# A change to a kernel

A Trainium2 kernel in Tile. Each change is traced through the code before it is run; then its result is given, and at the end why.

## The inputs

From the reference program:

~~~python
D_MODEL = 1024
BATCH = 1
SEQ = 1024
DEPTH = 1
DEC_BATCH = 1
DEC_SEQ = 32
PAST_LEN = 1024
CHUNK = 64
N_HEADS = 8
HEAD_DIM = 64
D_ATTN = N_HEADS * HEAD_DIM
D_CONV = D_MODEL // 2
CONV_WIDTH = 31
D_FF = ((8 * D_MODEL // 3 + 255) // 256) * 256
Q_BLOCK = 128
RMS_EPS = 1e-6
LN_EPS = 1e-5
NEG = -1e30
D_IN = 2 * D_CONV + 3 * D_ATTN + N_HEADS + 2 * D_MODEL
kernel_name = "hybrid_conformer_fox_stream_step"
_drawn_inputs = setup_inputs
def setup_inputs(seed: int = 0) -> dict:
    key = jax.random.key(seed)
    ks = jax.random.split(key, 24)
    L = DEPTH
    def nrm(k, shape, scale):
        return jax.random.normal(k, shape, jnp.float32) * scale
    return {
        "x_prompt": nrm(ks[0], (BATCH, SEQ, D_MODEL), 1.0),
        "x_sample": nrm(ks[1], (DEC_BATCH, DEC_SEQ, D_MODEL), 1.0),
        "cache_k": nrm(ks[2], (L, DEC_BATCH, PAST_LEN, N_HEADS, HEAD_DIM), 1.0),
        "cache_v": nrm(ks[3], (L, DEC_BATCH, PAST_LEN, N_HEADS, HEAD_DIM), 1.0),
        "cache_logf": jax.nn.log_sigmoid(nrm(ks[4], (L, DEC_BATCH, PAST_LEN, N_HEADS), 1.0) + 3.0),
        "state_conv": nrm(ks[5], (L, DEC_BATCH, CONV_WIDTH - 1, D_CONV), 1.0),
        "norm_mix_g": 1.0 + nrm(ks[6], (L, D_MODEL), 0.02),
        "w_in": nrm(ks[7], (L, D_MODEL, D_IN), D_MODEL ** -0.5),
        "b_f": jax.random.uniform(ks[8], (L, N_HEADS), jnp.float32, 1.0, 5.0),
        "w_dw": nrm(ks[9], (L, CONV_WIDTH, D_CONV), CONV_WIDTH ** -0.5),
        "b_dw": nrm(ks[10], (L, D_CONV), 0.02),
        "ln_g": 1.0 + nrm(ks[11], (L, D_CONV), 0.02),
        "ln_b": nrm(ks[12], (L, D_CONV), 0.02),
        "w_conv_pw": nrm(ks[13], (L, D_CONV, D_MODEL), D_CONV ** -0.5),
        "w_attn_o": nrm(ks[14], (L, D_ATTN, D_MODEL), D_ATTN ** -0.5),
        "w_out": nrm(ks[15], (L, D_MODEL, D_MODEL), D_MODEL ** -0.5),
        "norm_ffn_g": 1.0 + nrm(ks[16], (L, D_MODEL), 0.02),
        "w_gate": nrm(ks[17], (L, D_MODEL, D_FF), D_MODEL ** -0.5),
        "w_up": nrm(ks[18], (L, D_MODEL, D_FF), D_MODEL ** -0.5),
        "w_down": nrm(ks[19], (L, D_FF, D_MODEL), D_FF ** -0.5),
        "final_norm_g": 1.0 + nrm(ks[20], (D_MODEL,), 0.02),
    }
def setup_inputs(seed=0):
    import zlib
    import numpy as np
    out = dict(_drawn_inputs(seed))
    spreads = {}
    factors = {'cache_logf': 3.483,
     'b_dw': 4.112,
     'ln_g': 6.708,
     'ln_b': 8.0,
     'norm_ffn_g': 4.089,
     'final_norm_g': 2.942}
    for name, (base, spread) in spreads.items():
        noise = np.random.default_rng([zlib.crc32(name.encode()), seed]).standard_normal(out[name].shape)
        drawn = base * np.exp(spread * noise) if base else spread * noise
        out[name] = __import__('jax').numpy.asarray(drawn.astype(out[name].dtype))
    for name, factor in factors.items():
        out[name] = (out[name] * factor).astype(out[name].dtype)
    return out
~~~

## The kernel

This version passes the check below. Parts that the changes do not touch are left out, as marked.

~~~python
from collections import deque
from contextlib import ExitStack
import concourse.bass as bass
import concourse.tile as tile
from concourse import mybir
from concourse.masks import make_identity
F32 = mybir.dt.float32
FR = mybir.dt.float32r
AF = mybir.ActivationFunctionType
ALU = mybir.AluOpType
PSUM = bass.MemoryType.PSUM
DRAM = bass.MemoryType.DRAM
P = 128
NP = 1024
NS = 32
T = NP + NS
NCH = 3
CH = T // NCH
TT = (128, 128, 96)
KD = 8
H = 8
DC = 512
NFF = 22
W_Q, W_K, W_V, W_F, W_GC, W_GA = 1024, 1536, 2048, 2560, 2568, 3592
HIST = 30
FF_PARTS = (4, 5, 5, 5, 3)
CW = 264
N_A, N_B, N_D = 14, 16, 8
N_WX = 6
RMS_EPS = 1e-6
LN_EPS = 1e-5
BIG = 1e30
N_U = 24
N_C = 55
SLACK = 0.65
LOOK = 1
# ... lines 37 to 42 left out
WARM = 20
A_SUMS = {1: ((0, 0), (1, 1), ALU.add), 2: ((1, 0), (1, 1), ALU.add), 3: ((0, 0),), 4: ((1, 1),),
          5: ((0, 0), (0, 1), ALU.add), 6: ((1, 0), (0, 0), ALU.subtract), 7: ((0, 1), (1, 1), ALU.subtract)}
B_SUMS = {1: ((0, 0), (1, 1), ALU.add), 2: ((0, 0),), 3: ((0, 1), (1, 1), ALU.subtract),
# ... lines 47 to 55 stand in the diff
class Plan:
    def __init__(self, slack):
        self.pe = self.act = self.dve = 0.0
        self.s_free, self.t_free = 0.0, [0.0, 0.0]
# ... lines 60 to 75 left out
class Thread:
    def __init__(self, gen):
        self.gen, self.at, self.alive = gen, 0.0, True
    def run(self, now):
        if not self.alive or (self.at is not None and self.at > now):
            return False
        try:
            before = self.at
            self.at = next(self.gen)
            return not (before is None and self.at is None)
# ... lines 86 to 88 left out
class Stream:
# ... lines 90 to 92 left out
    def step(self):
        try:
            if self.ahead:
                with self.tc.high_priority(self.ahead):
                    next(self.gen)
            else:
                next(self.gen)
        except StopIteration:
            self.alive = False
    def tick(self):
        self.credit += self.rate
        while self.alive and self.credit >= 1.0:
            self.credit -= 1.0
            self.step()
class Builder:
    def __init__(self, ctx, tc, I, O):
        self.tc, self.nc, self.I, self.O = tc, tc.nc, I, O
        pool = lambda **kw: ctx.enter_context(tc.tile_pool(**kw))
        self.const = pool(name="const", bufs=1)
        self.sp = pool(name="small", bufs=4)
        self.dram = pool(name="scratch", bufs=1, space=DRAM)
        self.rawp = pool(name="raws", bufs=2, side="right")
        self.wtp = pool(name="weights", bufs=4, side="right")
        self.phase = ExitStack()
        pool = lambda **kw: self.phase.enter_context(tc.tile_pool(**kw))
        self.up = pool(name="units", bufs=N_U)
        self.cp = pool(name="chunks", bufs=N_C)
        self.pd = pool(name="psd", bufs=3, space=PSUM)
        self.pS = pool(name="pss", bufs=1, space=PSUM)
        self.pt = pool(name="pst", bufs=2, space=PSUM)
        self.po = pool(name="pso", bufs=1, space=PSUM)
        self.n = 0
# ... lines 125 to 129 left out
    def name(self, s):
        self.n += 1
        return f"{s}{self.n}"
    def U(self, shape, dt=F32, s="u"):
        return self.up.tile([P] + list(shape), dt, tag="u", name=self.name(s))
# ... lines 135 to 137 left out
        return self.rawp.tile([P, KD, P], F32, tag="raw", name=self.name("raw"))[:, 0:k, :]
    def w_tile(self, s, k):
        return self.wtp.tile([P, KD, P], FR, tag="w", name=self.name(s))[:, 0:k, :]
    def S(self, shape, s="s"):
        return self.sp.tile(shape, F32, tag="s" + "x".join(map(str, shape)), name=self.name(s))
    def K(self, shape, s, dt=F32):
        return self.const.tile(shape, dt, tag=s, name=s)
    def psd(self):
        return self.pd.tile([P, 512], F32, tag="d", name=self.name("pd"))
    def pss(self):
        return self.pS.tile([P, 1024], F32, tag="s", name=self.name("ps"))
    def pst(self):
        return self.pt.tile([P, 512], F32, tag="t", name=self.name("pt"))
# ... lines 151 to 161 left out
    def run_threads(self):
        while any(t.run(self.plan.pe) for t in self.threads):
            self.threads = [t for t in self.threads if t.alive]
    def drain_threads(self):
        while self.threads:
            self.run_threads()
            known = [t.at for t in self.threads if t.at is not None]
            if self.threads:
                self.plan.pe = max(self.plan.pe + 0.1, min(known, default=0.0))
    def task(self, fn, delay=2):
        self.tasks.append((self.clock + delay, fn))
    def drain_tasks(self):
        while self.tasks:
            self.tasks.popleft()[1]()
    def drain_one(self, s):
        while s.alive:
            s.step()
    def drain(self, s):
        while s.alive:
            self.tick()
    def split(self, src, hi, lo, lo_engine=None, hi_engine=None):
        nc = self.nc
        if hi_engine is None:
            nc.scalar.copy(hi, src)
        else:
            hi_engine.tensor_copy(hi, src)
        (lo_engine or nc.gpsimd).tensor_tensor(lo, src, f32(hi), ALU.subtract)
# ... lines 189 to 207 left out
        nc.scalar.activation(a, ps, AF.Identity, bias=eps_tile, scale=scale)
        nc.scalar.activation(r, ps, AF.Ln, bias=eps_tile, scale=scale)
        nc.scalar.activation(r, r, AF.Exp, scale=-0.5)
# ... lines 211 to 215 left out
        self.col, at = {}, 0
# ... lines 217 to 226 left out
    def late_loads(self):
        nc, I = self.nc, self.I
        for nm in list(self.col)[1:]:
            self.row_load(nm, nc.sync)
        self.dwr = self.U([DC], s="dwr")
        nc.sync.dma_start(self.dwr[0:31], I["w_dw"][0])
        self.st = self.U([DC], s="st")
# ... lines 234 to 240 left out
    def constants(self):
        nc, I = self.nc, self.I
        self.vec = self.K([P, self.nrows], "vec")
        self.ident = self.K([P, P], "ident")
        make_identity(nc, self.ident)
        self.ones = self.K([P, P], "ones")
# ... lines 247 to 250 left out
        self.eps_rms = self.K([P, 1], "eps_rms")
        nc.vector.memset(self.eps_rms, RMS_EPS)
        self.eps_ln = self.K([P, 1], "eps_ln")
        nc.vector.memset(self.eps_ln, LN_EPS)
        self.warm = self.S([P, 1])
        nc.scalar.activation(self.warm, self.eps_rms, AF.Sqrt)
        t = self.pso()
        for _ in range(WARM):
            self.transpose(t[:, 0:P], self.ident, P)
    def vectors(self, names):
        nc = self.nc
        t = self.pst()
        for nm in names:
            o, n = self.col[nm]
            self.transpose(t[:, o:o + n], self.rows.pop(nm)[0:n], n)
        o, e = self.col[names[0]][0], sum(self.col[names[-1]])
        nc.vector.tensor_copy(self.vec[:, o:e], t[:, o:e])
    def late_constants(self):
        nc = self.nc
        self.vectors(list(self.col)[1:])
        self.lnb2 = self.K([P, 4], "lnb2")
        at = self.col["ln_b"][0]
        nc.vector.tensor_scalar(self.lnb2, self.vec[:, at:at + 4], 0.5, None, op0=ALU.mult)
        self.wdw = self.K([P, 4, 31], "wdw")
        t = self.pst()
        for i in range(4):
            self.transpose(t[:, 31 * i:31 * i + 31], self.dwr[0:31, i * P:(i + 1) * P], 31)
        nc.vector.tensor_copy(self.wdw.rearrange("p a b -> p (a b)"), t[:, 0:124])
        self.dwr = None
        self.cus = self.U([4, HIST + NS], s="cus")
        t = self.pst()
# ... lines 282 to 285 left out
        wf = self.wf = self.U([KD, 2 * H], FR, "wf")
        nc.scalar.copy(wf[:, :, 0:H], self.wfr)
        nc.vector.tensor_tensor(wf[:, :, H:2 * H], self.wfr, f32(wf[:, :, 0:H]), ALU.subtract)
# ... lines 289 to 292 left out
    def jobs(self):
        I = self.I
        w_in = I["w_in"][0].rearrange("(k p) n -> p k n", p=P)
        L = []
        win = lambda o: L.append((w_in[:, :, o:o + P], KD))
# ... lines 298 to 303 left out
        gate = lambda s, j: win((W_GC, W_GA)[s] + P * j)
        for s, j in self.early:
            gate(s, j)
# ... lines 307 to 310 left out
        for s, j in self.late:
            gate(s, j)
        for w in (I["w_conv_pw"][0], I["w_attn_o"][0]):
            w = w.rearrange("(k p) n -> p k n", p=P)
            for j in range(8):
                L.append((w[:, :, P * j:P * j + P], 4))
        self.L = L
        self.raw, self.w = {}, {}
        self.at = 0
    def w_load(self, i, unit=False):
# ... lines 321 to 325 left out
    def w_split(self, i, unit=False, lo_engine=None, hi_engine=None):
# ... lines 327 to 340 left out
        hi, lo = w
# ... lines 342 to 362 left out
    def dense_group(self, n, rhs, evacs, before=lambda c: None):
# ... lines 364 to 378 left out
    def load_x(self, c, after=lambda r: None):
        nc, I = self.nc, self.I
        tiles = []
# ... lines 382 to 422 left out
    def x_transposed(self, c, k, xs, t=None):
# ... lines 424 to 439 left out
        hi, lo = self.C(FR, "xh"), self.C(FR, "xl")
# ... lines 441 to 449 left out
        hi, lo = self.C(FR, "xh"), self.C(FR, "xl")
        g = self.g("norm_mix_g", k)
        nc.scalar.activation(hi, t, AF.Copy, scale=g)
        raw = self.C(s="xT")
        nc.scalar.copy(raw, t)
        nc.vector.scalar_tensor_tensor(lo, raw, g, f32(hi), op0=ALU.mult, op1=ALU.subtract)
        self.xn[k, c] = (hi, lo)
        nc.sync.dma_start(self.xT[k, :, CH * c:CH * c + CH], raw)
    def first_products(self, xs):
# ... lines 459 to 467 left out
        def step(c, n=1):
# ... lines 469 to 518 left out
    def first_chunks(self, xs):
        for c in range(NCH):
# ... lines 521 to 529 left out
            if c == 1:
# ... lines 531 to 540 left out
                self.drain_one(pst)
# ... lines 542 to 549 left out
            if c == 0:
                pst = st
# ... lines 552 to 573 left out
    def prep(self, c, xs):
        for _ in self.stats[c]:
            yield
        todo = [self.x_feature(c, k, xs) for k in range(KD)]
        for k in range(KD + 3):
            for i in (k, k - 1, k - 2, k - 3):
                if 0 <= i < KD:
                    next(todo[i], None)
            if c == 1 and k in (0, 1, 3, 6):
                next(self.stats[2])
            yield
    def glu(self, t, c, ps, is_gate, scale=None):
# ... lines 586 to 624 left out
    def sample_conv(self):
        nc = self.nc
        acc = self.accs = self.C(s="accs")[:, 0:P].rearrange("p (t n) -> p t n", n=NS)
# ... lines 628 to 635 left out
    def conv(self):
        nc = self.nc
        for t in range(4):
            while not self.cu_done.get(t):
                yield
            acc = self.acc[t] = self.U([T], s="acc")
# ... lines 642 to 653 left out
        self.accs = None
        self.cu = None
    def norm_conv(self):
        nc, acc, plan = self.nc, self.acc, self.plan
        self.acc = None
        cs = lambda c: slice(CH * c, CH * c + CH)
# ... lines 660 to 693 left out
        nc.scalar.activation(r, r, AF.Exp, scale=-0.5)
# ... lines 695 to 727 left out
        nc, I = self.nc, self.I
# ... lines 729 to 741 left out
    def forget(self):
# ... lines 743 to 749 left out
        ws = self.U([9, 16 + 4 * H], s="ws")
# ... lines 751 to 764 left out
        s2 = a
# ... lines 766 to 775 left out
        for _ in range(3):
# ... lines 777 to 805 left out
    def evac_v(self, p, c, ps):
# ... lines 807 to 815 left out
        def part(s):
# ... lines 817 to 834 left out
    def evac_k(self, p, c, ps):
# ... lines 836 to 841 left out
        cs = slice(CH * c, CH * c + n)
        nc.scalar.copy(kf[:, CH * c:CH * c + CH], ps)
        for hh in range(2):
# ... lines 845 to 853 left out
        def part(s):
# ... lines 855 to 873 left out
        hi, lo = self.C(FR, "qh"), self.C(FR, "ql")
        nc.scalar.activation(hi, ps, AF.Copy, scale=-0.125)
# ... lines 876 to 888 left out
    def attention(self):
# ... lines 890 to 893 left out
        def prep(n):
            p, hh, g = items[n]
            h = 2 * p + hh
            if g == 0:
                ckb[p, hh] = self.U([NP], s="ckb")
                nc.sync.dma_start(ckb[p, hh], self.cT[0, h:h + 1, 0:NP].to_broadcast([P, NP]))
            if g % 2 == 0:
                qt[p, hh, g // 2] = self.q_load(p, hh, g // 2)
        def bias(n):
            p, hh, g = items[n]
# ... lines 904 to 910 left out
        def scores(n, b):
            p, hh, g = items[n]
# ... lines 913 to 923 left out
            mx, z = self.S([P, 1]), self.S([P, 1])
# ... lines 925 to 954 left out
        def values(n, j, pt, o):
            p, hh, g = items[n]
# ... lines 957 to 961 left out
        def finish(n, o):
            p, hh, g = items[n]
# ... lines 964 to 976 left out
        def score_thread():
            for n in range(N):
                p, hh, g = items[n]
# ... lines 980 to 1036 left out
    def sample_attention(self, u):
        nc, I = self.nc, self.I
# ... lines 1039 to 1074 left out
        s2 = self.pst()
# ... lines 1076 to 1085 left out
        nc.scalar.activation(l, l, AF.Exp, bias=m2, scale=-1.0, accum_out=z)
# ... lines 1087 to 1123 left out
    def gates(self, blocks):
        nc = self.nc
        for s, j in blocks:
            def evac(c, ps):
                x = self.C(s="gate")
                if (s, j) in self.late:
                    nc.scalar.copy(x, ps)
                else:
                    nc.scalar.activation(x, ps, AF.Sigmoid)
                nc.sync.dma_start(self.gd[s, j, :, CH * c:CH * c + CH], x)
                if (s, j) == self.late[-3] and c < 2:
                    g = self.U([T], s="g")
# ... lines 1136 to 1140 left out
    def gate_load(self, s, j, c):
        x = self.C(s="gate")
        self.nc.sync.dma_start(x, self.gd[s, j, :, CH * c:CH * c + CH])
        return x
    def conv_operand(self, c):
# ... lines 1146 to 1148 left out
        for t in range(4):
            self.cc[t, c] = self.C(FR, "cch"), self.C(FR, "ccl")
            for i, x in enumerate(self.cc[t, c]):
                nc.sync.dma_start(f32(x), self.ccd[t, i, :, CH * c:CH * c + CH])
    def mixers(self, region):
# ... lines 1154 to 1156 left out
        def gated(j):
            for i in (j, j + 1):
                if i < 8 and i not in loaded:
                    loaded[i] = [self.gate_load(0, i, c) for c in range(NCH)]
# ... lines 1161 to 1167 stand in the diff
            self.dense(rc, gated(j))
        self.cc.clear()
        self.drain_threads()
        region.close()
    def pools(self):
        self.phase.close()
        self.phase = ExitStack()
        return lambda **kw: self.phase.enter_context(self.tc.tile_pool(reuse_waits="tile", **kw))
    def tokens_in_pairs(self):
        pool = self.pools()
        self.pa, self.pb = pool(name="first", bufs=N_A), pool(name="second", bufs=N_B)
        self.tp = pool(name="passing", bufs=N_D)
        self.wx = pool(name="weights2", bufs=N_WX)
        self.rawx = pool(name="raws2", bufs=2)
        self.sums = pool(name="sums", bufs=2)
        self.pd = pool(name="psd2", bufs=7, space=PSUM)
        self.pt = pool(name="pst2", bufs=1, space=PSUM)
        I = self.I
# ... lines 1186 to 1188 left out
        self.start_queue([x for x, _ in self.L[-8:]] + [cols(rows(I["w_out"][0]), j) for _ in range(2) for j in range(8)], 4)
        for i in range(2):
            self.raws[i] = self.raw.pop(n - 8 + i)
# ... lines 1192 to 1194 left out
    def Q(self, pool, dt=F32, s="q"):
        return pool.tile([P, 4, CW], dt, tag="q", name=self.name(s))
    def D(self, s="d"):
        return self.tp.tile([P, 2, CW], F32, tag="d", name=self.name(s))
    def start_queue(self, queue, slots):
        self.queue, self.slots, self.raws, self.taken, self.begun = queue, slots, {}, 0, 0
    def fetch(self, ahead):
# ... lines 1202 to 1208 stand in the diff
    def raw_in_turn(self, i, k):
        if i < 2:
            return self.raw_tile(k)
        return self.rawx.tile([P, KD, P], F32, tag="raw", name=self.name("rawx"))[:, 0:k, :]
    def take(self):
        self.fetch(1)
# ... lines 1215 to 1221 stand in the diff
            t = self.w_tile("whl", KD)
# ... lines 1223 to 1230 stand in the diff
        m, total = 0, 3 * hi.shape[1]
        for k in range(hi.shape[1]):
            xh, xl = rhs(k)
# ... lines 1234 to 1236 left out
    def attn_out(self):
        nc = self.nc
        late = set(self.late)
        o = []
        for c in range(4):
# ... lines 1242 to 1256 stand in the diff
            nc.vector.tensor_mul(g[:, c, :], ps[:, :CW], g[:, c, :])
        def sums(j, g, m, p):
# ... lines 1259 to 1309 stand in the diff
                 for _ in range(2)]
# ... lines 1311 to 1324 stand in the diff
                    h[j // 4, c] = self.Q((self.pa, self.pb)[p], s="h")
                ps = self.psd()
                self.block_products(ps, wj, lambda k: (x[:, 2 * (k % 2) + c, :] for x in self.mx[p, k // 2]), CW)
                x = h[j // 4, c][:, j % 4, :]
                nc.vector.tensor_add(x, ps[:, :CW], xt[:, c, :])
# ... lines 1330 to 1360 stand in the diff
        a = None
# ... lines 1362 to 1367 stand in the diff
                if q not in normed:
                    normed.add(q)
                    for k in range(4):
                        x = h[q][:, k, :]
                        nc.vector.scalar_tensor_tensor(x, x, self.g("norm_ffn_g", 4 * q[0] + k), r[:, q[1], :], op0=ALU.mult,
                                                       op1=ALU.mult)
                    yield
            if len(normed) == 4:
                r = None
            x = h[terms[0]]
            if len(terms) > 1:
                x = self.Q(self.pb, s="sum")
                nc.vector.tensor_tensor(x, h[terms[0]], h[terms[1]], terms[2])
            for q in terms[:2]:
# ... lines 1382 to 1392 stand in the diff
        def prep(steps):
            for step in steps.split():
                at = int(step[1])
                i = ORDER[at]
                terms = A_SUMS[i]
                a = [r[b][:, 4 * h:4 * h + 4, :] for b, h in terms[:2]]
                if step[0] == "s":
                    if len(terms) > 1:
                        sums[i] = self.sums.tile([P, 4, P], F32, tag="s", name=self.name("ws"))
                        nc.vector.tensor_tensor(sums[i], a[0], a[1], terms[2])
                else:
                    t = pools[at].tile([P, KD, P], FR, tag="w", name=self.name("whl"))
                    out[i] = t[:, 0:4, :], t[:, 4:8, :]
                    self.split(sums.pop(i, a[0]), *out[i], lo_engine)
                a = None
                if len(out) == 7:
                    r.clear()
            return out
        return prep
    def seven_products(self, w, p, between):
# ... lines 1413 to 1418 left out
        add = lambda out, a, b, op=ALU.add: nc.vector.tensor_tensor(out, a, b, op)
        for i in ORDER:
            b = BANK[i]
            first = b not in banks
            if first:
                banks[b] = self.psd()[:, :CW]
            hi, lo = w[i]
            zh, zl = self.z[p][i]
            for k in range(4):
                for m, (x, z) in enumerate(((hi, zh), (hi, zl), (lo, zh))):
                    nc.tensor.matmul(banks[b], x[:, k, :], z[:, k, :], start=first and k == m == 0,
                                     stop=i not in copies and k == 3 and m == 2, skip_group_check=True)
            between()
            if i in copies:
                nc.scalar.copy(copies[i], banks[b])
            if i == 2:
                nc.gpsimd.tensor_tensor(t2, t2, t5, ALU.add)
                nc.gpsimd.tensor_tensor(t1, t1, t2, ALU.subtract)
            if i == 6:
                add(t1, banks["d"], t1)
            if i == 7:
                add(t2, banks["a"], t2, ALU.subtract)
            if i == 3:
                nc.scalar.activation(y1, banks["b"], AF.Silu)
                add(t1, banks["b"], t1)
                nc.vector.tensor_mul(y1, t1, y1)
            if i == 4:
                add(t2, banks["c"], t2)
# ... lines 1447 to 1449 left out
    def unit_load(self, f):
        out = []
        for i, src in enumerate(self.units[f]):
            r = self.raw_in_turn(2 * self.turn + i, KD)
            self.nc.sync.dma_start(r, src)
            out.append(r)
        self.turn = 1 - self.turn
        return out
    def ffn_up(self):
        nc = self.nc
        order = list(range(NFF)) + [0]
        self.turn = 0
        raws = deque([self.unit_load(order[1]), self.unit_load(order[2])])
        w, work = self.unit, self.work
        self.unit = self.work = None
        for n, f in enumerate(order):
            cur, prep = w, None
            if raws:
                prep = self.unit_weights(raws.popleft(), nc.gpsimd if n else nc.vector, [self.wtp] * 3 + [self.wx] * 4)
            steps = (STEPS_0, STEPS_1, STEPS)[min(n, 2)]
            step = 0
            for p in (0, 1) if 0 < n < NFF else (n > 0,):
                def between():
                    nonlocal w, step
                    if prep and step in steps:
# ... lines 1475 to 1481 stand in the diff
                y = self.seven_products(cur, p, between)
                o = 2 * CW * p
                queue = nc.scalar if n == NFF else nc.sync
                queue.dma_start(self.hidd[f, :, o:o + 2 * CW], y.rearrange("p c n -> p (c n)"))
                y = None
            if n + 3 < len(order):
# ... lines 1488 to 1497 stand in the diff
        wd = self.I["w_down"][0].rearrange("(k p) n -> p k n", p=P)
        queue, f0 = [], 1
        for nf in FF_PARTS[:-1]:
            queue += [wd[:, f0:f0 + nf, P * j:P * j + P] for j in range(8)]
            f0 += nf
        queue += [wd[:, f:f + 1, :].rearrange("p o (k n) -> p (o k) n", n=P) for f in (*range(f0, NFF), 0)]
        self.start_queue(queue, 2)
        self.h = []
# ... lines 1506 to 1514 stand in the diff
                    nc.sync.dma_start(x[:, cs], self.hidd[(f0 + f) % NFF, :, cs])
            for cs in chunks:
# ... lines 1517 to 1526 stand in the diff
            for j in range(KD):
                if part == 0:
                    h = self.U([T], s="h")
                    nc.sync.dma_start(h, self.hd[j])
                    self.h.append(h)
                h, wj = self.h[j], w
                self.fetch(2)
# ... lines 1534 to 1540 stand in the diff
                    s = h[:, CH * c:CH * c + CH]
                    nc.vector.tensor_add(s, ps[:, :CH], s)
            hid = nxt
    def last_part(self, nf, rh):
        nc, I = self.nc, self.I
        ws = []
        for f in range(nf):
            r = self.take()
            hi, lo = self.U([KD, P], FR, "whi"), self.U([KD, P], FR, "wlo")
            self.split(r, hi, lo)
            ws.append((hi, lo))
        self.gf = self.U([NP], s="gf")
        nc.sync.dma_start(self.gf, I["final_norm_g"].rearrange("(o n) -> o n", o=1).to_broadcast([P, NP]))
        self.npair = 0
        ht = []
        for c in range(NCH - 1):
            for j in range(KD):
                ps = self.psd()
                m = 0
                for f in range(nf):
                    xh, xl = rh(f, c)
                    hi, lo = ws[f]
                    for a, b in ((hi, xh), (hi, xl), (lo, xh)):
                        nc.tensor.matmul(ps[:, :CH], a[:, j, :], b, start=(m == 0), stop=(m == 3 * nf - 1))
# ... lines 1565 to 1569 left out
            if c == 0:
                self.streams.append(Stream(self.residual_rows(ht), ROW_RATE))
            self.streams.append(Stream(self.output(c), OUT_RATE))
        c = NCH - 1
        while len(ht) < len(TT):
            self.tick()
        for r, n in enumerate(TT):
# ... lines 1577 to 1580 left out
            for s, (a, e) in enumerate(parts):
                ps = self.psd()
# ... lines 1583 to 1599 left out
        return self.U([NP], s="y")
# ... lines 1601 to 1633 left out
    def write_rows(self, c, r, x, ss, y):
# ... lines 1635 to 1647 left out
        if c < NCH - 1:
            nc.vector.tensor_mul(rstd[:n], rstd[:n], q[:n])
            for s in range(2):
                cols = slice(512 * s, 512 * s + 512)
                nc.vector.scalar_tensor_tensor(y[:n, cols], x[s][:n], rstd[:n], self.gf[:n, cols], op0=ALU.mult,
                                               op1=ALU.mult)
        elif r + 1 < len(TT):
            nc.vector.tensor_mul(rstd[:n], rstd[:n], q[:n])
            nc.scalar.activation(y[:n], x[:n], AF.Copy, scale=rstd[:n])
        else:
            nc.vector.tensor_scalar(y[:n], x[:n], rstd[:n], q[:n], op0=ALU.mult, op1=ALU.mult)
        e = min(t0 + n, NP)
# ... lines 1660 to 1662 left out
    def build(self):
        nc = self.nc
        self.xn, self.sg, self.cu, self.cu_done, self.acc = {}, {}, {}, {}, {}
        self.vf, self.v, self.kf, self.k, self.ready = {}, {}, {}, {}, {}
        self.mx, self.z, self.cc = {}, {}, {}
        self.c_done, self.rbc, self.loaded = False, {}, {}
        self.M = {"p": mybir.EngineType.PE, "a": mybir.EngineType.Activation, "d": mybir.EngineType.DVE}
        self.w_engine = nc.gpsimd
        D = lambda shape, s: self.dram.tile(shape, F32, name=s)
        self.xT = D([KD, P, T], "xT")
        self.qd = D([4, 2, P, NP], "qd")
        self.cT = D([2, H, T], "cT")
        self.od = D([4, P, NP], "od")
        self.ccd = D([4, 2, P, T], "ccd")
        self.gd = D([2, KD, P, T], "gd")
        self.md, self.hd = D([KD, P, T], "md"), D([KD, P, T], "hd")
        self.hidd = D([NFF, P, T], "hidd")
# ... lines 1680 to 1685 left out
        with self.tc.manual_schedule(engines={mybir.EngineType.SP}):
            r0 = self.raw[0] = self.raw_tile(KD)
            half = lambda s: nc.sync.dma_start(r0[:, 4 * s:4 * s + 4, :], self.L[0][0][:, 4 * s:4 * s + 4, :])
            xs = {0: self.load_x(0, lambda r: r == 0 and half(0))}
            half(1)
            self.w_load(1)
            xs[1] = self.load_x(1)
            self.w_load(2, True)
            self.w_load(3, True)
            xs[2] = self.load_x(2)
        self.constants()
        self.vs = self.K([P, DC], "vs")
        self.qbd = self.K([P, 4, 64], "qbd")
        nc.gpsimd.memset(self.qbd, 0.0)
        self.ksf, self.os = self.K([P, 4, NS], "ksf"), self.K([P, 4, NS], "os")
        with self.tc.manual_schedule(engines=set(self.M.values())):
            self.first_products(xs)
            self.late_loads()
            self.first_chunks(xs)
        for i in range(4):
            del self.w[i], self.raw[i]
        self.at = 4
        xs.clear()
        cv = Stream(self.conv(), CONV_RATE)
        self.w_engine = nc.vector
        self.streams.append(cv)
# ... lines 1712 to 1715 left out
        region = ExitStack()
# ... lines 1717 to 1719 left out
        self.streams.append(Stream(self.forget(), FORGET_RATE))
        for p in range(4):
# ... lines 1722 to 1724 left out
            if p == 0:
# ... lines 1726 to 1728 left out
                region.close()
                region.enter_context(self.tc.manual_schedule(engines={M["p"]}))
                self.attention()
        self.task(lambda: nc.sync.dma_start(tok("v_sample"), self.vs[0:NS]))
        while self.norm.alive:
            self.tick()
# ... lines 1735 to 1750 stand in the diff
        "final_norm_g"]
_OUTS = [("y_prompt", (1, 1024, 1024)), ("y_sample", (1, 32, 1024)), ("k_prompt", (1, 1, 1024, 8, 64)),
         ("v_prompt", (1, 1, 1024, 8, 64)), ("logf_prompt", (1, 1, 1024, 8)), ("conv_prompt", (1, 1, 30, 512)),
         ("k_sample", (1, 1, 32, 8, 64)), ("v_sample", (1, 1, 32, 8, 64)), ("logf_sample", (1, 1, 32, 8)),
         ("conv_sample", (1, 1, 30, 512))]
def kernel(**inputs):
# ... lines 1757 to 1760 left out
    arrays, I, O = {}, {}, {}
    for name in _INS:
        a = _np.ascontiguousarray(inputs[name])
        arrays[f"in_{name}"] = a
        I[name] = nc.dram_tensor(f"in_{name}", a.shape, F32, kind="ExternalInput").ap()
    for name, shape in _OUTS:
        O[name] = nc.dram_tensor(f"out_{name}", shape, F32, kind="ExternalOutput").ap()
# ... lines 1768 to 1770 left out
    return tuple(r.results[0][f"out_{name}"] for name, _ in _OUTS)
~~~

## The check

Each version is built for the chip and then run in the instruction-level simulator with its race detector on. The run must end, and the outputs must be finite and agree with the reference within bounds. A version can fail by a data race, a semaphore race, a deadlock, NaN or inf, wrong values, a read of memory that it has not written, or a refusal by the build. The simulator fills memory that was never written with NaN and refuses most reads of bytes that still belong to an earlier tile. Tile gives a tile its slot at its first write; tiles of one tag take their slots in the order in which the code first writes them, while other ready work may be reordered; a deadlock over slots is found when the kernel is built.

## Change 1, to the kernel above

~~~diff
--- before.py
+++ after.py
@@ -47,9 +47,10 @@
           4: ((1, 0), (0, 0), ALU.subtract), 5: ((1, 1),), 6: ((0, 0), (0, 1), ALU.add), 7: ((1, 0), (1, 1), ALU.add)}
 ORDER = (1, 5, 2, 6, 7, 3, 4)
 EARLY = (1, 5, 7, 4, 3, 2, 6)
-STEPS = {0: "s0", 1: "p0", 2: "s3", 3: "p3", 4: "s4", 5: "p4", 8: "s1", 9: "p1 s2", 10: "p2", 11: "p5", 13: "p6"}
-STEPS_0 = {0: "s0", 1: "p0 s1", 2: "p1 s2", 3: "p2 s3", 4: "p3 s4", 5: "p4 p5", 6: "p6"}
-STEPS_1 = {7: "s0", 8: "p0 s3", 9: "p3 s4", 10: "p4 s1", 11: "p1 s2", 12: "p2 p5", 13: "p6"}
+STEPS = {0: "s0", 1: "p0", 2: "s3", 3: "p3", 4: "s4", 5: "p4", 8: "s1", 9: "s2 p1", 10: "p2", 11: "p5", 13: "p6"}
+STEPS_0 = {0: "s0", 1: "s1 p0", 2: "s2 p1", 3: "s3 p2", 4: "s4 p3", 5: "p4 p5", 6: "p6"}
+STEPS_1 = {7: "s0", 8: "s3 p0", 9: "s4 p3", 10: "s1 p4", 11: "s2 p1", 12: "p2 p5", 13: "p6"}
+FIRST = {1: "s0", 2: "s1 p0", 3: "s2 p1", 4: "s3 p2", 5: "s4 p3", 6: "p4", 7: "p5"}
 BANK = {1: "a", 5: "b", 2: "c", 6: "d", 7: "a", 3: "b", 4: "c"}
 def f32(ap):
     return ap.bitcast(F32)
@@ -1161,7 +1162,7 @@
             x = loaded.pop(j)
             def evac(c, ps):
                 nc.vector.tensor_mul(x[c], ps, x[c])
-                (nc.sync if j < 7 else nc.scalar).dma_start(self.md[j, :, CH * c:CH * c + CH], x[c])
+                (nc.sync if j < 7 else nc.gpsimd).dma_start(self.md[j, :, CH * c:CH * c + CH], x[c])
             return evac
         self.dense_group(2, rc, (gated(0), gated(1)))
         for j in range(2, 8):
@@ -1202,7 +1203,7 @@
         while self.begun < min(self.taken + ahead, len(self.queue)):
             i, src = self.begun, self.queue[self.begun]
             k = src.shape[1]
-            r = self.raw_in_turn(i % self.slots, k)
+            r = self.raw_in_turn(i % self.slots if i >= 4 else 0, k)
             self.nc.sync.dma_start(r, src)
             self.raws[i] = r
             self.begun += 1
@@ -1215,7 +1216,7 @@
         r = self.raws.pop(self.taken)
         self.taken += 1
         return r
-    def block(self, lo_engine=None):
+    def block(self, later=False):
         r = self.take()
         k = r.shape[1]
         if k <= 4:
@@ -1223,8 +1224,11 @@
             hi, lo = t[:, 0:k, :], t[:, 4:4 + k, :]
         else:
             hi, lo = self.w_tile("whi", k), self.w_tile("wlo", k)
-        with self.tc.high_priority(150):
-            self.split(r, hi, lo, lo_engine)
+        self.nc.scalar.copy(hi, r)
+        low = lambda engine: engine.tensor_tensor(lo, r, f32(hi), ALU.subtract)
+        if later:
+            return (hi, lo), low
+        low(self.nc.gpsimd)
         return hi, lo
     def block_products(self, ps, w, rhs, n):
         hi, lo = w
@@ -1242,15 +1246,21 @@
             o.append(self.Q(self.pa, s="o"))
             e = min(CW, NP - CW * c)
             nc.sync.dma_start(o[c][:, :, 0:e], self.od[:, :, CW * c:CW * c + e].rearrange("a p n -> p a n"))
-        self.fetch(4)
         def loads(j):
             out = [self.Q(pool, s="gate") for pool in (self.pa, self.pb if j < 3 else self.pa)]
             for x, src in zip(out, (self.gd[1, j], self.md[j])):
                 nc.sync.dma_start(x.rearrange("p c n -> p (c n)"), src)
+            return out
+        oh, mx, lows = {}, {}, []
+        def split_o(c):
+            x = o.pop(0)
+            if c == 3:
+                nc.vector.tensor_copy(x[:, :, NP - CW * c:CW], self.os)
+            oh[c] = self.Q(self.pa, FR, "oh"), self.Q(self.pa, FR, "ol")
+            self.split(x, *oh[c], nc.vector)
+        def gate(j, g):
             if (1, j) in late:
-                nc.scalar.activation(out[0], out[0], AF.Sigmoid)
-            return out
-        oh = {}
+                nc.scalar.activation(g, g, AF.Sigmoid)
         def products(j, w, g, c):
             ps = self.psd()
             self.block_products(ps, w, lambda k: (oh[c][0][:, k, :], oh[c][1][:, k, :]), CW)
@@ -1259,51 +1269,66 @@
             if j % 2 == 0:
                 mx[p, j // 2] = self.Q(self.pb, FR, "mh"), self.Q(self.pb, FR, "ml")
             cs = slice(2 * p, 2 * p + 2)
-            nc.vector.tensor_add(g[:, cs, :], g[:, cs, :], m[:, cs, :])
+            x = g[:, cs, :]
+            nc.vector.tensor_add(x, x, m[:, cs, :])
             b = 2 * (j % 2)
-            hi, lo = (x[:, b:b + 2, :] for x in mx[p, j // 2])
-            self.split(g[:, cs, :], hi, lo, nc.vector)
-        mx = {}
-        ws = [self.block() for _ in range(3)]
-        gm = []
+            hi, lo = (t[:, b:b + 2, :] for t in mx[p, j // 2])
+            nc.scalar.copy(hi, x)
+            lows.append(lambda: nc.vector.tensor_tensor(lo, x, f32(hi), ALU.subtract))
+        def low():
+            while lows:
+                lows.pop(0)()
+        split_o(0)
+        ws = [self.block() for _ in range(2)]
+        gm = [loads(j) for j in range(3)]
+        split_o(1)
+        self.fetch(2)
+        for j in range(3):
+            gate(j, gm[j][0])
         for c in range(4):
-            x = o.pop(0)
-            if c == 3:
-                nc.vector.tensor_copy(x[:, :, NP - CW * c:CW], self.os)
-            oh[c] = self.Q(self.pa, FR, "oh"), self.Q(self.pa, FR, "ol")
-            self.split(x, *oh[c], nc.vector)
-            x = None
-            if c == 0:
-                gm = [loads(j) for j in range(3)]
             for j in range(3):
+                if j == 2 and c == 0:
+                    ws.append(self.block())
                 products(j, ws[j], gm[j][0], c)
                 if c % 2:
                     sums(j, *gm[j], c // 2)
+            low()
+            if c < 2:
+                split_o(c + 2)
             if c == 2:
+                nxt = loads(3)
+                self.fetch(3)
                 w = self.block()
         ws, gm = None, None
-        nxt = loads(3)
         for j in range(3, 8):
             (g, m), wj = nxt, w
+            gate(j, g)
             self.fetch(3)
             nxt = loads(j + 1) if j < 7 else None
             w = self.block()
             for c in range(4):
                 products(j, wj, g, c)
-                if c % 2:
+                if c % 2 == 0:
+                    low()
+                else:
                     sums(j, g, m, c // 2)
             g = m = None
+        low()
         self.mx = mx
         return w
     def out_proj(self, w):
         nc = self.nc
-        xts = []
+        xts, accs = [], []
         work = None
         self.z = [{}, {}]
         def xt_load(p, j):
             xts.append(self.D("xt"))
             o = 2 * CW * p
             nc.sync.dma_start(xts[-1].rearrange("p c n -> p (c n)"), self.xT[j, :, o:o + 2 * CW])
+        def sum_squares():
+            if len(accs) == 2:
+                x = accs.pop()
+                nc.vector.tensor_add(accs[0], accs[0], x)
         order = [(p, j) for p in range(2) for j in range(8)]
         xt_load(0, 0)
         first = [self.Q(self.pa, s="raw").rearrange("p c n -> p (c n)")[:, 0:NP].rearrange("p (k n) -> p k n", n=P)
@@ -1311,14 +1336,13 @@
         for r, src in zip(first, self.units[0]):
             nc.sync.dma_start(r, src)
         prep = self.unit_weights(first, nc.vector, [self.wx] * 6 + [self.wtp])
+        h = {}
         for n, (p, j) in enumerate(order):
-            if j == 0:
-                h, acc = {}, None
             self.fetch(3)
             if n + 1 < len(order):
                 xt_load(*order[n + 1])
             wj, xt = w, xts.pop(0)
-            w = self.block(nc.vector) if n + 1 < len(order) else None
+            w, low = self.block(True) if n + 1 < len(order) else (None, None)
             sq = self.D("sq")
             for c in range(2):
                 if j % 4 == 0:
@@ -1330,31 +1354,35 @@
                 o = CW * (2 * p + c)
                 nc.sync.dma_start(self.hd[j, :, o:o + CW], x)
                 nc.scalar.activation(sq[:, c, :], x, AF.Square)
-                if work:
-                    next(work, None)
-            if acc is None:
-                acc = sq
-            else:
-                nc.vector.tensor_add(acc, acc, sq)
-            if n in (1, 2, 3, 4, 5, 6):
-                prep(f"s{n - 1} p{n - 1}")
+                if c == 0:
+                    if low:
+                        low(nc.vector)
+                    sum_squares()
+                    if n == 8:
+                        work = self.pair_operand(0, h0, accs.pop(), EARLY)
+                        h0 = None
+                elif n in FIRST:
+                    prep(FIRST[n])
+                for _ in range(1 + (n > 8 and c == 1)):
+                    next(work or iter(()), None)
+            accs.append(sq)
             if j == 7:
                 for k in range(4):
                     del self.mx[p, k]
-                for _ in work or ():
-                    pass
-                work = self.pair_operand(p, h, acc, (EARLY, ORDER)[p])
-        self.unit, self.work = prep("p6"), work
+                if p == 0:
+                    h0, h = h, {}
+        sum_squares()
+        for _ in work:
+            pass
+        self.unit, self.work = prep("p6"), self.pair_operand(1, h, accs.pop(), ORDER)
     def pair_operand(self, p, h, acc, order):
         nc = self.nc
         a, r = self.D("na"), self.D("nr")
-        for c in range(2):
-            t = self.pst()
+        for c, t in enumerate((self.pst(), self.psd())):
             nc.tensor.matmul(t[:, :CW], self.ones, acc[:, c, :], start=True, stop=True)
-            nc.scalar.activation(a[:, c, :], t[:, :CW], AF.Identity, bias=self.eps_rms, scale=1.0 / 1024)
-            nc.scalar.activation(r[:, c, :], t[:, :CW], AF.Ln, bias=self.eps_rms, scale=1.0 / 1024)
+            nc.vector.tensor_scalar(a[:, c, :], t[:, :CW], 1.0 / 1024, RMS_EPS, op0=ALU.mult, op1=ALU.add)
         acc = None
-        nc.scalar.activation(r, r, AF.Exp, scale=-0.5)
+        nc.vector.tensor_scalar(r, a, -0.5, None, op0=ALU.pow)
         nc.vector.scalar_tensor_tensor(a, a, -0.5, r, op0=ALU.mult, op1=ALU.mult)
         nc.vector.tensor_mul(a, a, r)
         nc.vector.scalar_tensor_tensor(r, a, 1.5, r, op0=ALU.add, op1=ALU.mult)
@@ -1362,6 +1390,8 @@
         yield
         left = {q: sum(q in B_SUMS[i] for i in order) for q in h}
         normed = set()
+        low = None
+        pool = (self.pa, self.pb)[p]
         for i in order:
             terms = B_SUMS[i]
             for q in terms[:2]:
@@ -1382,11 +1412,19 @@
                 left[q] -= 1
                 if left[q] == 0:
                     del h[q]
-            pool = (self.pa, self.pb)[p]
-            self.z[p][i] = self.Q(pool, FR, "zh"), self.Q(pool, FR, "zl")
-            self.split(x, *self.z[p][i], nc.vector)
+            hi = self.Q(pool, FR, "zh")
+            nc.scalar.copy(hi, x)
+            yield
+            if low:
+                self.low_part(p, pool, *low)
+            low = i, x, hi
             x = None
             yield
+        self.low_part(p, pool, *low)
+    def low_part(self, p, pool, i, x, hi):
+        lo = self.Q(pool, FR, "zl")
+        self.nc.vector.tensor_tensor(lo, x, f32(hi), ALU.subtract)
+        self.z[p][i] = hi, lo
     def unit_weights(self, r, lo_engine, pools):
         nc = self.nc
         out, sums = {}, {}
@@ -1475,7 +1513,8 @@
                         w = prep(steps[step])
                     step += 1
                     if n < 2 and p == 0 and n + step > 2:
-                        next(work, None)
+                        for _ in range(1 + (n + step > 3)):
+                            next(work, None)
                 if n == p == 1:
                     for _ in work:
                         pass
@@ -1488,10 +1527,11 @@
                 raws.append(self.unit_load(order[n + 3]))
             cur = prep = None
         self.z = w = None
-    def ffn_down(self):
+    def ffn_down(self, region):
         nc = self.nc
         pool = self.pools()
-        self.up = pool(name="units2", bufs=34)
+        first = pool(name="hidden", bufs=3 * FF_PARTS[0])
+        self.up = pool(name="units2", bufs=34 - 3 * FF_PARTS[0])
         self.pd = pool(name="psd3", bufs=4, space=PSUM)
         self.pS = pool(name="pss3", bufs=1, space=PSUM)
         self.pt = pool(name="pst3", bufs=2, space=PSUM)
@@ -1506,9 +1546,12 @@
         f0 = 1
         self.fetch(2)
         w = self.block()
-        def hidden(f0, nf):
-            out = [(self.U([T], FR, "hh"), self.U([T], FR, "hl")) for _ in range(nf)]
-            xs = [self.U([T], s="hid") for _ in range(nf)]
+        def hidden(f0, part):
+            nf = FF_PARTS[part]
+            pool = self.up if part % 2 else first
+            new = lambda pool, dt, s: pool.tile([P, T], dt, tag="u", name=self.name(s))
+            out = [(new(pool, FR, "hh"), new(pool, FR, "hl")) for _ in range(nf)]
+            xs = [new(self.up if part else first, F32, "hid") for _ in range(nf)]
             chunks = [slice(CH * c, CH * c + CH) for c in range(NCH)]
             for cs in chunks if f0 == 1 else (slice(0, T),):
                 for f, x in enumerate(xs):
@@ -1517,10 +1560,11 @@
                 for x, (hi, lo) in zip(xs, out):
                     self.split(x[:, cs], hi[:, cs], lo[:, cs], nc.vector)
             return out
-        hid = hidden(f0, FF_PARTS[0])
+        hid = hidden(f0, 0)
         for part, nf in enumerate(FF_PARTS):
             rh = self.runit(hid)
             if part == len(FF_PARTS) - 1:
+                region.close()
                 self.last_part(nf, rh)
                 return
             f0 += nf
@@ -1534,7 +1578,7 @@
                 if j < KD - 1 or part + 2 < len(FF_PARTS):
                     w = self.block()
                 if j == 4:
-                    nxt = hidden(f0, FF_PARTS[part + 1])
+                    nxt = hidden(f0, part + 1)
                 for c in range(NCH):
                     ps = self.psd()
                     self.block_products(ps, wj, lambda k: rh(k, c), CH)
@@ -1735,16 +1779,13 @@
         self.gates(self.late)
         self.mixers(region)
         E = mybir.EngineType
-        region.enter_context(self.tc.manual_schedule(engines={E.PE, E.SP}))
+        region.enter_context(self.tc.manual_schedule(engines={E.PE, E.SP, E.Activation, E.DVE, E.Pool}))
         self.tokens_in_pairs()
         self.out_proj(self.attn_out())
-        region.close()
-        region.enter_context(self.tc.manual_schedule(engines={E.PE, E.SP, E.Activation, E.DVE, E.Pool}))
         self.ffn_up()
         region.close()
-        region.enter_context(self.tc.manual_schedule(engines={E.PE, E.SP}))
-        self.ffn_down()
-        region.close()
+        region.enter_context(self.tc.manual_schedule(engines={E.SP}))
+        self.ffn_down(region)
         self.phase.close()
 _INS = ["x_prompt", "x_sample", "cache_k", "cache_v", "cache_logf", "state_conv", "norm_mix_g", "w_in", "b_f", "w_dw",
         "b_dw", "ln_g", "ln_b", "w_conv_pw", "w_attn_o", "w_out", "norm_ffn_g", "w_gate", "w_up", "w_down",
~~~

### Trace

**1. The diff, hunk by hunk.**
- `STEPS`, `STEPS_0`, `STEPS_1`: "s" now precedes "p" in a slot. New `FIRST`. These touch the `sums` pool (2 buffers).
- `mixers`: the j = 7 store moves to the gpsimd queue.
- `fetch`: queue entries below 4 go to `rawp` (2 slots).
- `block`: optional deferred low part, and `high_priority` is gone.
- `attn_out`: `split_o`, `gate`, deferred `lows`, later loads. Touches `pa` (14), `pb` (16), `wtp` (4), raws.
- `out_proj`: `accs`, `h0`, `FIRST`. `pair_operand` for p = 0 now starts at n = 8, c = 0.
- `pair_operand`: PSUM read by DVE, `ALU.pow`, one `psd` bank. zl is written one item late by `low_part`.
- `ffn_up`: extra `next(work, None)` calls.
- `ffn_down`: pool "hidden" with 12 slots, units2 with 22, region closed before `last_part`.
- `build`: all five engines are manual from `tokens_in_pairs` through `ffn_up`. `ffn_down` is manual on SP only.

**2. The `sums` pool.** Does "s1 p0" need three slots? At `FIRST[2]`, s0 is live and s1 makes two; p0 pops s0. At n = 3, s2 joins s1, and p1 pops s1. `STEPS_1` at 9: s3 is live, s4 makes two, p3 pops s3. Two slots suffice.

**3. Store on gpsimd.** A plain fp32 copy from SBUF to DRAM is legal on that queue, and Tile tracks `self.md`.

**4. Raw slots.** After two blocks, `fetch(2)` loads entries 2 and 3 into the `rawp` slots of 0 and 1. At c = 2, taken = 3 and `fetch(3)` loads 4 and 5, both in `rawp` while 3 is untaken. Entry 5 waits for the split of 3, which ACT and Pool issue in the following `block()`. Nothing ahead of that split on those engines needs an SP load issued after entry 5, so there is no cycle. In `out_proj`, the old `low` still holds entry t−1 while t..t+2 are present: four consecutive residues, two per pool, which fits.

**5. `pa` and `pb` in `attn_out`.** `pa` by count: 4 o, 2 oh, 3 gates with o0 gone = 8; after `split_o(3)`, 8 oh + 3 = 11; `loads(3)` makes 13. For j = 4: 8 oh, g of j = 3 held by `lows`, g and m of 4, and two for 5, total 13 of 14. `pb`: 3 m and 8 mx peak at 11, ending at 16 mx once the m tiles are gone. It fits.

**6. `accs` and the D pool.** n = 0 leaves [sq0]; n = 1 leaves two; n = 2 merges. At n = 8, c = 0, [acc, sq7] merges and is popped whole. Live D tiles: 2 xt, sq, at most 2 accs, a, r: seven of 8. The last pair is merged after the loop. Correct.

**7. `pow`.** `tensor_scalar(r, a, -0.5, None, op0=ALU.pow)` acts on positive SBUF data and is followed by the Newton refinement. The Trainium skill does not say how this op rounds; nothing printed refuses it. The PSUM read by `tensor_scalar` is a single PSUM input, which is legal.

**8. `pa` in `out_proj`, p = 0.** Who holds the 14 slots? `first = [self.Q(self.pa, s="raw")...` takes two raws. `unit_weights` drops them only under `if len(out) == 7: r.clear()`, reached by p6. By `FIRST[7]`, p0 to p5 are done. p6 is `ORDER[6]` = 4, with `A_SUMS[4] = ((1, 1),)`, so its split reads raw 1 directly. Hence raw 1 still has accessors to come: the ACT copy and the `nc.vector` low part. Raw 0 was last read by p5 (`A_SUMS[3]` = (0,0)).

The z tiles of p = 0 also come from `pool = (self.pa, self.pb)[p]`, i.e. `pa`: seven zh and seven zl. `self.z` keeps them for `ffn_up`. Sums come from `pb`.

**9. Running `EARLY` = (1, 5, 7, 4, 3, 2, 6).** First writes of z: zh1, zh5, zl1, zh7, zl5, zh4, zl7, zh3, zl4, zh2, zl3, zh6, zl2, zl6. The last source tile still held is h(0,0): item 2 has `terms = ((0, 0),)`, so `low = 2, x, hi` keeps h(0,0) itself until `low_part(2)`.

At zh6: 11 z + raw 0 + raw 1 + h(0,0) = 14. Raw 0's and h(0,1)'s accessors are all behind, so zh6 can have a slot. At zl2: 12 z + raw 1 + h(0,0) = 14, full. h(0,0) is read by the very instruction that writes zl2, so it cannot be released first. Raw 1 is released only after p6's splits. Even granting zl2 a slot, zl6 would be the 14th z beside raw 1, fifteen in 14 slots.

**10. Can p6 run before zl2 or zl6?** The code writes
`for _ in work: pass`
and then `self.unit, self.work = prep("p6"), ...`. The generator is thus exhausted before p6 is issued. `low_part` uses `self.nc.vector.tensor_tensor(lo, ...)`, and p6 uses `lo_engine` = `nc.vector`. Both are on DVE, with p6 later. In the previous version ACT and DVE were outside `manual_schedule(engines={E.PE, E.SP})` here, so p6's split, ready work writing another pool's tile (`wtp`), could be placed ahead of the waiting z write. Now `E.DVE` and `E.Activation` are in the set, so DVE's order is the program's. zl2 waits for raw 1; raw 1 waits for p6's DVE subtraction; that stands behind zl2. The cycle closes.

**11. Remaining places.** `ffn_down`, part 1: 8 h + 10 hid + 5 xs = 23 in 22 slots; the fifth xs load waits on the split of the first, which depends only on the first load, so no cycle. Part 2 likewise reaches 23, and its last lo waits on earlier splits. `last_part` has 8 h, 6 ws and gf = 15 of 22; the rest is in lines left out.

**12. Weighing.** The arithmetic and the early buffers hold up. The slot cycle in `pa` on DVE does not depend on timing, and is met at build, before any value is computed. The forecast is a deadlock: the z low part of p = 0 waits for a raw weight tile whose last reader, p6, follows it on the same manually ordered engine.

Verdict before the run: it deadlocks (chance of passing: 6 in 100).

### Result

The version deadlocked.

~~~text
DeadlockException: Deadlock detected!
Tile zl1544_9194 (needed by I-9195, InstTensorTensor from kernel.py::1426) is waiting for a slot of tag 'q' of pool 'first' (bufs=14); all of that tag's slots are held by h1406_8121, raw1400_8110, zh1493_8826, zh1500_8866, zh1510_8942, zh1514_8976, zh1526_9054, zh1534_9122, zh1542_9164, zl1502_8896, zl1512_8972, zl1522_9017, zl1532_9092, zl1535_9124.
If the tiles on a line above must be live at the same time, raise bufs= for their tag or give some of them another tag.
  line 1809, in kernel: with tile.TileContext(nc) as tc, ExitStack() as ctx:
~~~

## Trying a fix

Steps 9 and 10 found this. zl1544 is the low part of item 2, raw1400 is raw 1, h1406 is h(0,0), and seven zh and five zl complete the 14 holders. Only p6 can release raw1400. It must precede zl2 on DVE, yet follow the last products at n = 14, which free a slot of `wtp`.

~~~diff
--- before.py
+++ after.py
@@ -51,5 +51,5 @@
 STEPS_0 = {0: "s0", 1: "s1 p0", 2: "s2 p1", 3: "s3 p2", 4: "s4 p3", 5: "p4 p5", 6: "p6"}
 STEPS_1 = {7: "s0", 8: "s3 p0", 9: "s4 p3", 10: "s1 p4", 11: "s2 p1", 12: "p2 p5", 13: "p6"}
-FIRST = {1: "s0", 2: "s1 p0", 3: "s2 p1", 4: "s3 p2", 5: "s4 p3", 6: "p4", 7: "p5"}
+FIRST = {1: "s0", 2: "s1 p0", 3: "s2 p1", 4: "s3 p2", 5: "s4 p3", 6: "p4", 7: "p5", 14: "p6"}
 BANK = {1: "a", 5: "b", 2: "c", 6: "d", 7: "a", 3: "b", 4: "c"}
 def f32(ap):
@@ -1375,5 +1375,5 @@
         for _ in work:
             pass
-        self.unit, self.work = prep("p6"), self.pair_operand(1, h, accs.pop(), ORDER)
+        self.unit, self.work = prep(""), self.pair_operand(1, h, accs.pop(), ORDER)
     def pair_operand(self, p, h, acc, order):
         nc = self.nc
~~~

At n = 14, c = 1, 17 of 20 generator steps lie behind after c = 0 adds its one: zh6 is written, zl2 is not. p6 waits only for products already issued, then frees raw 1. zl2 makes 14, h(0,0) goes, and zl6 makes 14 again. In `wtp`, p6 takes a slot of the finished block beside the last block's two. The main risk is a fault that this one hid in `ffn_up`, `ffn_down` or the left-out lines. Chance of passing: 73 in 100.

The patched version was refused by the build.

~~~text
DOES NOT COMPILE: (TensorScalarPtr: I-8718)Source Kernel "kernel:"File "kernel.py",line 1385 [INTERNAL_ERROR] [NCC_IXCG864] ISA check failed
 6# 0x000055B1ED0A159B in bin/walrus_driver
[cut]
~~~

### A second try, on top of the first

The slot deadlock is gone: the build now reaches code generation, where another fault that the deadlock hid shows. The message names a TensorScalarPtr instruction, I-8718, at line 1385, refused with NCC_IXCG864 by an ISA check; the rest is cut. Counting from the diff's header `+1354,35`, line 1383 is the new `tensor_scalar` with `mult` and `add`, 1384 is `acc = None`, and 1385 is `nc.vector.tensor_scalar(r, a, -0.5, None, op0=ALU.pow)`. Its shape, fp32 SBUF tensors with one immediate and a second scalar of None, also occurs in `lnb2`, which the passing version builds with `mult`. So `pow` is the likely offender, and step 7 was wrong to accept it. A repair needs another reciprocal square root. `Ln` followed by `Exp` on ScalarE is what the passing version used; fed from `a`, it leaves the change's PSUM reads on VectorE. No other printed line uses `pow`.

~~~diff
--- before.py
+++ after.py
@@ -1383,5 +1383,6 @@
             nc.vector.tensor_scalar(a[:, c, :], t[:, :CW], 1.0 / 1024, RMS_EPS, op0=ALU.mult, op1=ALU.add)
         acc = None
-        nc.vector.tensor_scalar(r, a, -0.5, None, op0=ALU.pow)
+        nc.scalar.activation(r, a, AF.Ln)
+        nc.scalar.activation(r, r, AF.Exp, scale=-0.5)
         nc.vector.scalar_tensor_tensor(a, a, -0.5, r, op0=ALU.mult, op1=ALU.mult)
         nc.vector.tensor_mul(a, a, r)
~~~

`a` already holds the mean square plus `RMS_EPS`, so `Ln` needs no bias, and `Exp` with scale -0.5 seeds the same refinement as before. ScalarE now waits for VectorE's write of `a`, which waits for the `ones` matmul and sums issued earlier in program order, so no cycle follows. No tile is added. Values and races after the build have not yet been checked, nor has any other refusal that this one may have stopped short of. Chance of passing: 82 in 100.

The patched version passed the check.

The passed check confirms both patches: the slot cycle and the refused instruction are gone, though the patched version was not run on a chip. Both are cures; given up is `pow`, one VectorE instruction, for two on ScalarE. "17 of 20 generator steps lie behind" should be 18: two at n = 8, fifteen through n = 13, and one. Nor does the code show that p6 must "follow the last products at n = 14": the last products of an earlier block free a slot of `wtp` too, so an earlier place may also serve.

## Why change 1 failed

The rule is that a write must not wait for a slot when every holder's last use is that write itself or can come only after it, whether it stands behind it on a manually ordered engine or follows it through a chain of waits. The code decides it. Before the change, `{E.PE, E.SP}` left VectorE's order free, which likely let p6 go first.

The second rule comes from the build: it refuses this `tensor_scalar` with `ALU.pow`, while `Ln` and `Exp` on ScalarE pass.

On a chip. The build stops while the instructions are being ordered, so no program exists and nothing reaches a chip.

The trace in hindsight. Steps 8 to 10 decided the deadlock. Step 7's `pow` was refused once the build got that far: that nothing printed refuses an operation does not show that the build accepts it.

Step 11 is false twice. For part 1, "the fifth xs load waits on the split of the first": `hidden` is called at j == 4, with 5 h and 5 xs, so that load writes about the tenth tile; the 23rd is the eighth h. For part 2, "its last lo waits on earlier splits": those hi and lo are in `hidden`, 10 of 12 slots; the 23rd tile of `units2` is the fifth xs.

Its conclusion that no cycle arises stands: the patched version leaves those lines as they were and passed.

To carry over. When a change adds an engine to `manual_schedule`, list for each nearly full tag the last reader of every held tile. Check that, when a write needs a slot, at least one holder's last reader can finish without that write: it neither stands behind the write on an ordered engine nor waits for work that does.
